# Gate stage reworked to run in place in PSUM, with its credits and the stores to the residual stream moved

A Trainium2 kernel in raw Bass, reviewed for correctness before it was run.

## The reference

~~~python
import math
import jax, jax.numpy as jnp
from jax import lax
import numpy as np
D_MODEL = 1024
BATCH = 1
SEQ = 512
DEPTH = 2
CHUNK = 64
N_MIXERS = 2
N_A = (DEPTH + 1) // 2
N_B = DEPTH // 2
N_HEADS_A = 16
HEAD_DIM_A = D_MODEL // N_HEADS_A
Q_BLOCK = 128
D_RNN = D_MODEL
N_BLOCKS_B = 8
BLOCK_B = D_RNN // N_BLOCKS_B
CONV_B = 4
LRU_C = 8.0
D_FF = 2816
CONV_F = 3
D_PLE = 256
LN_EPS = 1e-5
ALPHA = (2.0 * DEPTH) ** 0.25
BETA = (8.0 * DEPTH) ** -0.25
kernel_name = "fox_rglru_deepnorm_convffn_hybrid"
def layer_norm(x, g, b):
    xf = x.astype(jnp.float32)
    mu = jnp.mean(xf, axis=-1, keepdims=True)
    xc = xf - mu
    var = jnp.mean(xc * xc, axis=-1, keepdims=True)
    y = xc * lax.rsqrt(var + LN_EPS) * g.astype(jnp.float32) + b.astype(jnp.float32)
    return y.astype(x.dtype)
def causal_dwconv(x, w, b):
    k, c = w.shape
    y = lax.conv_general_dilated(
        x, w[:, None, :].astype(x.dtype), window_strides=(1,), padding=[(k - 1, 0)],
        dimension_numbers=("NWC", "WIO", "NWC"), feature_group_count=c)
    return y + b.astype(x.dtype)
def forgetting_attention(x, w_in, b_f, w_out):
    bsz, s, _ = x.shape
    h, dh = N_HEADS_A, HEAD_DIM_A
    proj = x @ w_in
    q, k, v, fg = jnp.split(proj, [D_MODEL, 2 * D_MODEL, 3 * D_MODEL], axis=-1)
    q = q.reshape(bsz, s, h, dh).transpose(0, 2, 1, 3)
    k = k.reshape(bsz, s, h, dh).transpose(0, 2, 1, 3)
    v = v.reshape(bsz, s, h, dh).transpose(0, 2, 1, 3)
    log_f = jax.nn.log_sigmoid((fg + b_f).astype(jnp.float32))
    c = jnp.cumsum(log_f, axis=1).transpose(0, 2, 1)
    n_blk = s // Q_BLOCK
    qb = q.reshape(bsz, h, n_blk, Q_BLOCK, dh).transpose(2, 0, 1, 3, 4)
    cb = c.reshape(bsz, h, n_blk, Q_BLOCK).transpose(2, 0, 1, 3)
    pos_k = jnp.arange(s)
    scale = 1.0 / math.sqrt(dh)
    def one_block(args):
        q_i, c_i, i = args
        logits = jnp.einsum("bhqd,bhkd->bhqk", q_i, k).astype(jnp.float32) * scale
        logits = logits + c_i[..., None] - c[:, :, None, :]
        pos_q = i * Q_BLOCK + jnp.arange(Q_BLOCK)
        mask = pos_k[None, :] <= pos_q[:, None]
        logits = jnp.where(mask, logits, -jnp.inf)
        probs = jax.nn.softmax(logits, axis=-1)
        return jnp.einsum("bhqk,bhkd->bhqd", probs.astype(v.dtype), v)
    o = lax.map(one_block, (qb, cb, jnp.arange(n_blk)))
    o = o.transpose(1, 0, 3, 2, 4).reshape(bsz, s, D_MODEL)
    return o @ w_out
def rglru_block(x, w_in, conv_w, conv_b, w_a, b_a, w_i, b_i, lam, w_out):
    bsz, s, _ = x.shape
    proj = x @ w_in
    xb, gb = jnp.split(proj, [D_RNN], axis=-1)
    xb = causal_dwconv(xb, conv_w, conv_b)
    xh = xb.reshape(bsz, s, N_BLOCKS_B, BLOCK_B)
    r = jax.nn.sigmoid(jnp.einsum("bsnc,ncd->bsnd", xh, w_a) + b_a).reshape(bsz, s, D_RNN)
    ig = jax.nn.sigmoid(jnp.einsum("bsnc,ncd->bsnd", xh, w_i) + b_i).reshape(bsz, s, D_RNN)
    log_a = -LRU_C * r.astype(jnp.float32) * jax.nn.softplus(-lam.astype(jnp.float32))
    a = jnp.exp(log_a)
    mult = jnp.sqrt(-jnp.expm1(2.0 * log_a))
    u = mult * (ig * xb).astype(jnp.float32)
    def combine(left, right):
        a1, b1 = left
        a2, b2 = right
        return a1 * a2, a2 * b1 + b2
    _, hseq = lax.associative_scan(combine, (a, u), axis=1)
    y = hseq.astype(x.dtype) * jax.nn.gelu(gb)
    return y @ w_out
def conv_ffn(x, w_up, conv_w, conv_b, w_down):
    hdn = x @ w_up
    hdn = causal_dwconv(hdn, conv_w, conv_b)
    val, gate = jnp.split(hdn, [D_FF], axis=-1)
    return (jax.nn.gelu(gate) * val) @ w_down
def setup_inputs(seed: int = 0) -> dict:
    key = jax.random.key(seed)
    ks = jax.random.split(key, 32)
    f32 = jnp.float32
    nrm = lambda k, shape, sc: jax.random.normal(k, shape, f32) * sc
    x = nrm(ks[0], (BATCH, SEQ, D_MODEL), 1.0)
    p = nrm(ks[1], (DEPTH, BATCH, SEQ, D_PLE), 1.0)
    col_scale = jnp.concatenate([
        jnp.ones((2 * D_MODEL,), f32),
        jnp.full((D_MODEL,), BETA, f32),
        jnp.full((N_HEADS_A,), 0.1, f32)])
    a_w_in = nrm(ks[2], (N_A, D_MODEL, 3 * D_MODEL + N_HEADS_A), D_MODEL ** -0.5) * col_scale
    a_b_f = jnp.linspace(1.0, 6.0, N_HEADS_A, dtype=f32)[None, :] + nrm(ks[3], (N_A, N_HEADS_A), 0.1)
    a_w_out = nrm(ks[4], (N_A, D_MODEL, D_MODEL), D_MODEL ** -0.5 * BETA)
    b_w_in = nrm(ks[5], (N_B, D_MODEL, 2 * D_RNN), D_MODEL ** -0.5)
    b_conv_w = nrm(ks[6], (N_B, CONV_B, D_RNN), CONV_B ** -0.5)
    b_conv_b = nrm(ks[7], (N_B, D_RNN), 0.02)
    b_w_a = nrm(ks[8], (N_B, N_BLOCKS_B, BLOCK_B, BLOCK_B), BLOCK_B ** -0.5)
    b_b_a = nrm(ks[9], (N_B, N_BLOCKS_B, BLOCK_B), 0.02)
    b_w_i = nrm(ks[10], (N_B, N_BLOCKS_B, BLOCK_B, BLOCK_B), BLOCK_B ** -0.5)
    b_b_i = nrm(ks[11], (N_B, N_BLOCKS_B, BLOCK_B), 0.02)
    a_pow_c = jax.random.uniform(ks[12], (N_B, D_RNN), f32, 0.9, 0.999)
    a_base = a_pow_c ** (1.0 / LRU_C)
    b_lam = jnp.log(a_base) - jnp.log1p(-a_base)
    b_w_out = nrm(ks[13], (N_B, D_RNN, D_MODEL), D_RNN ** -0.5 * BETA)
    f_w_up = nrm(ks[14], (DEPTH, D_MODEL, 2 * D_FF), D_MODEL ** -0.5)
    f_conv_w = nrm(ks[15], (DEPTH, CONV_F, 2 * D_FF), CONV_F ** -0.5)
    f_conv_b = nrm(ks[16], (DEPTH, 2 * D_FF), 0.02)
    f_w_down = nrm(ks[17], (DEPTH, D_FF, D_MODEL), D_FF ** -0.5 * BETA)
    ln1_g = 1.0 + nrm(ks[18], (DEPTH, D_MODEL), 0.02)
    ln1_b = nrm(ks[19], (DEPTH, D_MODEL), 0.02)
    ln2_g = 1.0 + nrm(ks[20], (DEPTH, D_MODEL), 0.02)
    ln2_b = nrm(ks[21], (DEPTH, D_MODEL), 0.02)
    ple_w = nrm(ks[22], (DEPTH, D_PLE, D_MODEL), D_PLE ** -0.5 * BETA)
    ple_gate_w = nrm(ks[23], (DEPTH, D_MODEL, D_MODEL), D_MODEL ** -0.5)
    ple_gate_b = nrm(ks[24], (DEPTH, D_MODEL), 0.02)
    return {"x": x, "p": p,
            "a_w_in": a_w_in, "a_b_f": a_b_f, "a_w_out": a_w_out,
            "b_w_in": b_w_in, "b_conv_w": b_conv_w, "b_conv_b": b_conv_b,
            "b_w_a": b_w_a, "b_b_a": b_b_a, "b_w_i": b_w_i, "b_b_i": b_b_i,
            "b_lam": b_lam, "b_w_out": b_w_out,
            "f_w_up": f_w_up, "f_conv_w": f_conv_w, "f_conv_b": f_conv_b, "f_w_down": f_w_down,
            "ln1_g": ln1_g, "ln1_b": ln1_b, "ln2_g": ln2_g, "ln2_b": ln2_b,
            "ple_w": ple_w, "ple_gate_w": ple_gate_w, "ple_gate_b": ple_gate_b}
def reference(x, p, a_w_in, a_b_f, a_w_out,
              b_w_in, b_conv_w, b_conv_b, b_w_a, b_b_a, b_w_i, b_b_i, b_lam, b_w_out,
              f_w_up, f_conv_w, f_conv_b, f_w_down,
              ln1_g, ln1_b, ln2_g, ln2_b,
              ple_w, ple_gate_w, ple_gate_b):
    for i in range(DEPTH):
        j = i // N_MIXERS
        if i % N_MIXERS == 0:
            m = forgetting_attention(x, a_w_in[j], a_b_f[j], a_w_out[j])
        else:
            m = rglru_block(x, b_w_in[j], b_conv_w[j], b_conv_b[j], b_w_a[j], b_b_a[j],
                            b_w_i[j], b_b_i[j], b_lam[j], b_w_out[j])
        x = layer_norm(ALPHA * x + m, ln1_g[i], ln1_b[i])
        ff = conv_ffn(x, f_w_up[i], f_conv_w[i], f_conv_b[i], f_w_down[i])
        x = layer_norm(ALPHA * x + ff, ln2_g[i], ln2_b[i])
        gate = jax.nn.sigmoid(x @ ple_gate_w[i] + ple_gate_b[i])
        x = x + gate * (p[i] @ ple_w[i])
    return x
_drawn_inputs = setup_inputs
def setup_inputs(seed=0):
    import zlib
    import numpy as np
    out = dict(_drawn_inputs(seed))
    spreads = {}
    factors = {'b_conv_b': 2.724, 'b_b_a': 64.0, 'b_b_i': 52.981, 'f_conv_b': 6.27, 'ple_gate_b': 8.0}
    for name, (base, spread) in spreads.items():
        noise = np.random.default_rng([zlib.crc32(name.encode()), seed]).standard_normal(out[name].shape)
        drawn = base * np.exp(spread * noise) if base else spread * noise
        out[name] = __import__('jax').numpy.asarray(drawn.astype(out[name].dtype))
    for name, factor in factors.items():
        out[name] = (out[name] * factor).astype(out[name].dtype)
    return out
~~~

## The kernel before

This version passed the check below.

Parts that the change does not touch are left out, as marked.

~~~python
from contextlib import ExitStack
import concourse.bass as bass
from concourse import mybir
F32 = mybir.dt.float32
F32R = mybir.dt.float32r
BF16 = mybir.dt.bfloat16
ALU = mybir.AluOpType
ACT = mybir.ActivationFunctionType
AX_X = mybir.AxisListType.X
P = 128
SEQ = 512
D_MODEL = 1024
DEPTH = 2
HEADS = 16
HEAD_DIM = D_MODEL // HEADS
D_FF = 2816
D_PLE = 256
CONV_F = 3
CONV_B = 4
LN_EPS = 1e-5
ALPHA = (2.0 * DEPTH) ** 0.25
KT = D_MODEL // P
FT = D_FF // P
PAIRS = HEADS // 2
PLE_TILES = D_PLE // P
QT = SEQ // P
UNIT = KT * P
OUT_TOGETHER = 5
SHIFT_TILES = 3
SLOTS = 4
TURN_AT = 2
FIRST_AT = (1, 1, 4, 5, 6)
SECOND_AT = (0, 1, 3, 4, 5)
GATES_AT = (1, 4)
PARTS_AT = 4
PLE_AT = (1, 3)
EMB_READ = (0, 3, 5, 6, 7, 8, 8, 8, 8, 8)
MASKED = -3.0e38
LOG1P_TERMS = [1.0 / (2 * n + 1) for n in range(9)]
COLS = {}
# ... lines 41 to 51 left out
N_COLS = _columns()
# ... lines 53 to 87 left out
def hybrid_trunk_kernel(nc, xT, pT, w_square, w_down, w_forget, b_forget, w_lru, columns, outT):
    phases = plan()
    with ExitStack() as ctx:
        def sem(name):
            return ctx.enter_context(nc.semaphore(name))
        start = (nc.sbuf_base + 63) // 64 * 64
        size = 207 * 1024
        ctx.enter_context(nc.sbuf_tensor("arena", [P, size // 4], F32))
# ... lines 96 to 173 left out
        a = [next_at]
        next_hi = place("next_hi", [P, KT, SEQ], F32R, a)
        next_lo = place("next_lo", [P, KT, SEQ], F32R, a)
        banks = [ctx.enter_context(nc.psum_tensor(f"bank{n}", [P, SEQ], F32)) for n in range(8)]
        c_dram = nc.dram_tensor("forget_rows", (HEADS, 2, SEQ), F32, kind="Internal").ap()
# ... lines 179 to 183 left out
        consts_set = sem("consts_set")
        x_hi_ready, x_lo_ready = sem("x_hi_ready"), sem("x_lo_ready")
        mix_hi_ready, mix_lo_ready = sem("mix_hi_ready"), sem("mix_lo_ready")
        fg_done, fg_chan, fg_turned, fg_abs, fg_exp, fg_steps, fg_summed, fg_rows = (
            sem(n) for n in ("fg_done", "fg_chan", "fg_turned", "fg_abs", "fg_exp", "fg_steps", "fg_summed",
                             "fg_rows"))
        fg_stored, row_loaded = sem("fg_stored"), sem("row_loaded")
        q_read, q_ready, kv_read, k_ready = sem("q_read"), sem("q_ready"), sem("kv_read"), sem("k_ready")
        vt_done, vt_read = sem("vt_done"), sem("vt_read")
        s_done, max_ready, exp_ready, probs_ready = (sem("s_done"), sem("max_ready"), sem("exp_ready"),
                                                     sem("probs_ready"))
        pt_done, pt_read, pv_done = sem("pt_done"), sem("pt_read"), sem("pv_done")
        o_read = sem("o_read")
        tile_read = {n: sem(f"{n}_read") for n in phases if n not in ("qkv", "rgx", "rgg")}
        part_sum, shift_done, shift_ready, parts_ready, sum_ready, mean_done, var_done, var_ready = (
            sem(n) for n in ("part_sum", "shift_done", "shift_ready", "parts_ready", "sum_ready", "mean_done",
                             "var_done", "var_ready"))
        dev_ready, diag_ready, spread_done, scaled = (
            sem(n) for n in ("dev_ready", "diag_ready", "spread_done", "scaled"))
        dist_ready, square_done = sem("dist_ready"), sem("square_done")
        conv_first, conv_done, gelu_done, h_ready, h_hi_ready, h_lo_ready = (
            sem(n) for n in ("conv_first", "conv_done", "gelu_done", "h_ready", "h_hi_ready", "h_lo_ready"))
        p_loaded, p_hi_ready, p_lo_ready, gated, emb_added = (
            sem(n) for n in ("p_loaded", "p_hi_ready", "p_lo_ready", "gated", "emb_added"))
        lru_w_loaded = sem("lru_w_loaded")
        lam_exp, lam_abs = sem("lam_exp"), sem("lam_abs")
        rg_first, rg_conv, rg_gates, rg_sig, rg_input, rg_sqrt, rg_state, rg_gelu, rg_y = (
            sem(n) for n in ("rg_first", "rg_conv", "rg_gates", "rg_sig", "rg_input", "rg_sqrt", "rg_state",
                             "rg_gelu", "rg_y"))
        emb_done = sem("emb_done")
        stored = sem("stored")
        block = ctx.enter_context(nc.Block())
        def unit_start(widths, r):
            return sum(widths[:r % 3])
        def one(t, m):
            return t[:, m, :] if isinstance(m, int) else t[:, bass.ds(m, 1), :].rearrange("p a n -> p (a n)")
        def next_tiles(r):
            return ((), (0,), (1,), (2, 3))[r]
        @block.sync
        def _(sp):
            for n in range(KT // 4):
                sp.dma_start(x[:, 2 * n:2 * n + 2, :], xT[:, 2 * n:2 * n + 2, :]).then_inc(x_loaded[n], 16)
            square_first = [0]
            for name, ph in phases.items():
                base = square_first[0]
                n = len(ph.slots)
                with sp.Fori(0, ph.iters) as i:
                    for r, s in enumerate(ph.slots):
                        sp.wait_ge(unit_split, ph.slot_free(i, r))
                        w = ph.widths[r]
                        if name.startswith("down"):
                            c = unit_start(ph.widths, r)
                            src = w_down[bass.ds(i * (n // 3) + (int(name[-1]) * KT + r // 3), 1), :, c:c + w]
                        elif name in ("rgx", "rgg"):
                            at_unit = base + (r // 2) * 4 + r % 2 + (2 if name == "rgg" else 0)
                            src = w_square[bass.ds(i * 2 * n + at_unit, 1), :, :]
                        else:
                            src = w_square[bass.ds(i * n + (base + r), 1), :, :]
                        sp.dma_start(stage[:, s, 0:w],
                                     src.rearrange("a p n -> (a p) n")).then_inc(unit_loaded[s], 16)
                if name == "gate0":
                    sp.wait_ge(unit_used, phases["down0"].done(KT // 2 - 1, 5))
                    sp.dma_start(w_ai[:], w_lru.rearrange("m p n -> p m n")).then_inc(lru_w_loaded, 16)
                if name == "rgg":
                    square_first[0] += 2 * ph.iters * n
                elif name != "rgx" and not name.startswith("down"):
                    square_first[0] += ph.iters * n
            for m in range(KT):
                sp.wait_ge(emb_added, 4 + KT + m + 1)
                sp.dma_start(outT[m], x[:, m, :]).then_inc(stored, 16)
            sp.wait_ge(stored, 16 * KT)
        @block.gpsimd
        def _(pool):
            pool.sem_inc(unit_split, SLOTS)
            pool.memset(waiter[:], 0.0)
            pool.memset(shift_of[:], 1.0 / (SHIFT_TILES * P))
            pool.memset(mean_of[:], 1.0 / D_MODEL)
            pool.memset(less_shift[:], -1.0 / P)
            pool.memset(ident[:], 1.0)
            pool.memset(ident_bf[:], 1.0)
            pool.memset(mask_bf[:], 0.0)
            pool.memset(up_to[:], 1.0)
            pool.drain()
            pool.memset(q_a[HEAD_DIM:HEAD_DIM + 2, :, :].bitcast(F32), 1.0)
            pool.drain()
            for m in (ident, ident_bf):
                pool.affine_select(out=m[:], in_=m[:], compare_op=ALU.is_equal, fill=0.0, base=0,
                                   pattern=[[-1, P]], channel_multiplier=1)
            pool.affine_select(out=up_to[:, 0:P], in_=up_to[:, 0:P], compare_op=ALU.is_ge, fill=0.0, base=0,
                               pattern=[[1, P]], channel_multiplier=-1)
            pool.affine_select(out=mask_bf[:], in_=mask_bf[:], compare_op=ALU.is_ge, fill=MASKED, base=0,
                               pattern=[[-1, P]], channel_multiplier=1)
            pool.drain()
            pool.sem_inc(consts_set, 1)
            for ph in phases.values():
                with pool.Fori(0, ph.iters) as i:
                    for r, s in enumerate(ph.slots):
                        w = ph.widths[r]
                        pool.wait_ge(unit_loaded[s], ph.fills(i, r) * 16)
                        pool.wait_ge(unit_used, ph.slot_free(i, r))
                        pool.tensor_tensor(waiter[:], waiter[:], waiter[:], ALU.mult)
                        pool.drain()
                        pool.tensor_scalar(w_hi[:, s, 0:w], stage[:, s, 0:w], 1.0, 0.0, ALU.mult, ALU.add)
                        pool.drain()
                        pool.tensor_tensor(w_lo[:, s, 0:w], stage[:, s, 0:w], w_hi[:, s, 0:w].bitcast(F32),
                                           ALU.subtract).then_inc(unit_split, 1)
        @block.tensor
        def _(pe):
            pe.sem_inc(unit_used, SLOTS)
            def unit_ready(ph, i, r):
                pe.wait_ge(unit_split, ph.done(i, r))
            def three(out, s, c, m_hi, m_lo, first, last):
                pe.matmul(out, w_hi[:, s, c:c + P], m_hi, start=first, stop=False)
                pe.matmul(out, w_hi[:, s, c:c + P], m_lo, start=False, stop=False)
                return pe.matmul(out, w_lo[:, s, c:c + P], m_hi, start=False, stop=last)
            def whole_tile(ph, i, r, bank, hi, lo, beside={}):
                unit_ready(ph, i, r)
# ... lines 301 to 308 left out
            def token_sums(c, src, weights, start, stop):
                for t in range(QT):
                    mm = pe.matmul(banks[6][:, c + t:c + t + 1], src[:, t * P:(t + 1) * P], weights,
                                   start=start and t == 0, stop=stop, skip_group_check=True)
                return mm
            def norm_parts(n, step):
                if step == 0:
# ... lines 316 to 355 left out
            S_AT = [(3, 384), (4, 0), (3, 0), (2, 0)]
# ... lines 357 to 374 left out
            PT_AT = [(5, 0), (6, 0), (5, 0), (5, 256)]
# ... lines 376 to 403 left out
            def head(j, h, at):
# ... lines 405 to 410 left out
                return {k: (lambda todo=todo: [step() for step in todo]) for k, todo in beside.items()}
            pe.wait_ge(x_lo_ready, KT)
            project(0, 0, 0, {1: turn_forget})
            project(0, 1, 1, {3: sum_forget})
# ... lines 415 to 424 left out
            EARLY_OUT = [(k, r) for r in range(3) for k in range(KT - 1)]
# ... lines 426 to 441 left out
            def square_phase(name, hi, lo, hi_ready, lo_ready, count, together, wide, between=None,
# ... lines 443 to 449 left out
                for k, r, part in steps:
                    if (k, r) in started:
                        continue
                    if k == 0 and part == high:
                        unit_ready(ph, 0, r)
                        pe.wait_ge(tile_read[name], r + 1)
                        if bank_free is not None:
                            bank_free(r)
                    if (k, part) not in waited:
                        waited.add((k, part))
                        pe.wait_ge(hi_ready if part == high else lo_ready, count + k + 1)
                    s, c = ph.slots[r], k * P
                    if part == high:
# ... lines 463 to 470 left out
                with pe.Fori(1, ph.iters) as i:
                    for r in range(4):
                        pe.wait_ge(tile_read[name], i * 4 + (r + 1))
                        whole_tile(ph, i, r, r, hi, lo, beside_last if r == 3 else {})
            def down_tile(name, layer, i, half, beside={}):
                ph = phases[name]
                pe.wait_ge(tile_read[name], i * 2 + (half + 1))
                k = 0
                for part in range(3):
# ... lines 480 to 494 left out
            def ple_tiles(name, layer, a, b):
                ph = phases[name]
                for m in range(a, b):
# ... lines 498 to 501 left out
                    if m >= 4:
                        pe.wait_ge(tile_read[name], m - 3)
                    for k in range(PLE_TILES):
                        mm = three(banks[2 + m % 4][:], ph.slots[r], (c * 2 + k) * P, p_hi[:, k, :], p_lo[:, k, :],
# ... lines 506 to 510 left out
                if b == KT:
                    pe.wait_ge(tile_read[name], KT - 2)
            def rest_of_layer(layer):
                square_phase(f"out{layer}", mix_hi, mix_lo, mix_hi_ready, mix_lo_ready, layer * KT,
# ... lines 515 to 519 left out
                square_phase(f"up{layer}", x_hi, x_lo, x_hi_ready, x_lo_ready, (layer * 3 + 1) * KT, KT, 3)
                pe.wait_ge(tile_read[f"up{layer}"], 4 + 2 * FT - 2)
                down_rounds(f"down{layer}", layer, 0, KT // 4)
                norm_shift(2 * layer + 1)
# ... lines 524 to 546 left out
            def rg_tile(name, m, bank, beside={}):
                whole_tile(phases[name], m // 4, m % 4, bank, next_hi, next_lo, beside)
            pe.wait_ge(tile_read["gate0"], 4 + KT)
            pe.wait_ge(x_lo_ready, 3 * KT + 1)
            rg_tile("rgx", 0, 0, {k: (lambda k=k: pe.wait_ge(x_lo_ready, 3 * KT + k + 2)) for k in range(KT - 1)})
            rg_tile("rgx", 1, 1)
            pe.wait_ge(lru_w_loaded, 16)
# ... lines 554 to 562 left out
            for m in range(2, KT):
                if m < 6:
                    pe.wait_ge(rg_sig, KT - 1 if m < 4 else KT)
                    pe.wait_ge(rg_input, KT - 1 if m < 4 else KT)
                else:
                    pe.wait_ge(rg_state, m + 1)
# ... lines 569 to 571 left out
        def _(dve):
# ... lines 573 to 588 left out
            def norm_tile(n, m):
                xm = x[:, m, :]
                dve.tensor_tensor(dist[:, m % 2, :], xm, shift[:], ALU.subtract).then_inc(dist_ready, 1)
            def layer_norm(n, layer, g):
                def center(m):
# ... lines 594 to 602 left out
                dve.tensor_tensor(norm_stat[:, QT:2 * QT], banks[6][:, QT:2 * QT], norm_stat[:, 0:QT],
                                  ALU.subtract).then_inc(var_ready, 1)
                dve.wait_ge(dev_ready, n + 1)
                dve.reciprocal(norm_stat[:, 0:QT], norm_stat[:, QT:2 * QT])
# ... lines 607 to 614 left out
                for m in range(KT + 1):
# ... lines 616 to 619 left out
                    if m > 0:
                        dve.wait_ge(x_hi_ready, (x_round[0] * KT) + m)
                        dve.tensor_tensor(x_lo[:, m - 1, :], x[:, m - 1, :], x_hi[:, m - 1, :].bitcast(F32),
                                          ALU.subtract).then_inc(x_lo_ready, 1)
                    if m + 4 < KT:
                        center(m + 4)
# ... lines 626 to 628 left out
            def residual_phase(name, n, per_round, units):
                ph = phases[name]
                def residual(i, r, add_from, add_to):
# ... lines 632 to 634 left out
                    dve.scalar_tensor_tensor(xm, xm, ALPHA, banks[r][:], ALU.mult,
                                             ALU.add).then_inc(tile_read[name], 1)
                    dve.drain()
                    if add_from is not None:
# ... lines 639 to 665 left out
            for m in range(KT):
                dve.wait_ge(x_hi_ready, m + 1)
                dve.tensor_tensor(x_lo[:, m, :], x[:, m, :], x_hi[:, m, :].bitcast(F32),
                                  ALU.subtract).then_inc(x_lo_ready, 1)
            x_round[0] = 1
            dve.wait_ge(fg_done, 1)
            dve.tensor_scalar(z_chan[:], banks[5][0:HEADS, :], bf[:, 0:1], None, ALU.add).then_inc(fg_chan, 1)
            z, e, r0, r1, acc, minus_log = (fg[:, n, :] for n in range(6))
            dve.wait_ge(fg_turned, 1)
# ... lines 675 to 680 left out
            dve.drain()
            dve.scalar_tensor_tensor(minus_log, acc, 2.0, z, ALU.mult, ALU.add).then_inc(fg_steps, 1)
            lz, le, l0, l1, l2 = (lam4[:, n, :] for n in range(5))
            c = COLS["rg_lam"]
# ... lines 685 to 718 left out
            def normalise(j, h):
# ... lines 720 to 726 left out
                dve.drain()
                dve.sem_inc(probs_ready, 1)
            def mixed(j):
                dve.wait_ge(mix_hi_ready, j + 1)
                lo = mix_lo[:, bass.ds(j, 1), :].rearrange("p a n -> p (a n)")
                hi = mix_hi[:, bass.ds(j, 1), :].rearrange("p a n -> p (a n)")
                dve.tensor_tensor(lo, banks[7][:], hi.bitcast(F32), ALU.subtract)
                dve.drain()
                dve.sem_inc(mix_lo_ready, 1)
                dve.sem_inc(o_read, 1)
            dve.sem_inc(o_read, 1)
            queries(0, False)
            dve.wait_ge(fg_summed, 1)
            dve.tensor_copy(c_rows[:, 0, :], banks[7][0:HEADS, :])
            dve.drain()
            dve.tensor_tensor(c_rows[:, 1, :], banks[7][0:HEADS, :], c_rows[:, 0, :].bitcast(F32),
                              ALU.subtract).then_inc(fg_rows, 1)
            keys_low(0)
            dve.wait_ge(lam_exp, 1)
            log1p_twice(l0, le, l1, l1, l2)
            dve.tensor_scalar(lz, lz, 0.0, 4.0, ALU.max, ALU.mult)
            dve.drain()
            dve.scalar_tensor_tensor(lam4[:, 5, :], l2, 8.0, lz, ALU.mult, ALU.add)
            dve.drain()
            dve.tensor_scalar(lz, lam4[:, 5, :], -2.0, None, ALU.mult).then_inc(lam_abs, 1)
# ... lines 752 to 765 left out
            def conv_ffn(layer):
                name = f"up{layer}"
                base = COLS["conv", layer]
                with dve.Fori(0, FT // 2) as i:
                    for half in range(2):
                        for part in (1, 0):
                            r = half * 2 + part
                            c = (i * 4 + r) * (CONV_F + 1) + base
                            t = tmp[:, r, :]
                            dve.wait_ge(conv_first, layer * 2 * FT + i * 4 + (half * 2 + (2 - part)))
                            dve.scalar_tensor_tensor(t[:, 1:SEQ], banks[r][:, 0:SEQ - 1], cols[:, bass.ds(c + 1, 1)],
                                                     t[:, 1:SEQ], ALU.mult, ALU.add)
                            dve.drain()
                            dve.scalar_tensor_tensor(t[:, 2:SEQ], banks[r][:, 0:SEQ - 2], cols[:, bass.ds(c, 1)],
                                                     t[:, 2:SEQ], ALU.mult, ALU.add).then_inc(conv_done, 1)
                            dve.wait_ge(conv_done, layer * 2 * FT + i * 4 + (half * 2 + (2 - part)))
                        dve.sem_inc(tile_read[name], 2)
                        n = layer * FT + i * 2 + (half + 1)
                        dve.wait_ge(gelu_done, n)
                        dve.tensor_tensor(tmp[:, half * 2, :], tmp[:, half * 2, :], tmp[:, half * 2 + 1, :],
                                          ALU.mult).then_inc(h_ready, 1)
                        dve.wait_ge(h_hi_ready, n)
                        lo = h_lo[:, bass.ds(i * 2 + half, 1), :].rearrange("p a n -> p (a n)")
                        hi = h_hi[:, bass.ds(i * 2 + half, 1), :].rearrange("p a n -> p (a n)")
                        dve.tensor_tensor(lo, tmp[:, half * 2, :], hi.bitcast(F32), ALU.subtract)\
                            .then_inc(h_lo_ready, 1)
            def embed(layer):
                for k in range(PLE_TILES):
                    dve.wait_ge(p_hi_ready, layer * 2 + k + 1)
                    dve.tensor_tensor(p_lo[:, k, :], p_in[:, k, :], p_hi[:, k, :].bitcast(F32),
                                      ALU.subtract).then_inc(p_lo_ready, 1)
            def gate(layer):
                last = layer == DEPTH - 1
                with dve.Fori(0, 2) as i:
                    for r in range(4):
                        m = i * 4 + r
                        xm = x[:, bass.ds(m, 1), :].rearrange("p a n -> p (a n)")
                        dve.wait_ge(gated, i * 4 + (layer * KT + r + 1))
                        dve.tensor_tensor(tmp[:, r, :], tmp[:, r, :],
                                          emb[:, bass.ds(m, 1), :].rearrange("p a n -> p (a n)"), ALU.mult)
                        dve.drain()
                        dve.tensor_tensor(xm, xm, tmp[:, r, :], ALU.add).then_inc(emb_added, 1)
                        dve.drain()
                        if not last:
                            for m in next_tiles(r):
                                dve.wait_ge(x_hi_ready, i * 4 + (x_round[0] * KT + m + 1))
                                dve.tensor_tensor(one(next_lo, i * 4 + m), one(x, i * 4 + m),
                                                  one(next_hi, i * 4 + m).bitcast(F32),
                                                  ALU.subtract).then_inc(x_lo_ready, 1)
                x_round[0] += not last
            def rest_of_layer(layer):
                residual_phase(f"out{layer}", 2 * layer, 4, 1)
                dve.sem_inc(tile_read[f"up{layer}"], 4)
                layer_norm(2 * layer, layer, "ln1_g")
                dve.sem_inc(tile_read[f"down{layer}"], 2)
                conv_ffn(layer)
                embed(layer)
                residual_phase(f"down{layer}", 2 * layer + 1, 2, 3)
                layer_norm(2 * layer + 1, layer, "ln2_g")
                gate(layer)
            dve.sem_inc(h_lo_ready, 2)
            dve.sem_inc(emb_added, 4)
            for layer in range(DEPTH):
                dve.sem_inc(tile_read[f"out{layer}"], 4)
            rest_of_layer(0)
            def rg_convolve(m):
                c = m * (CONV_B + 1) + COLS["rg_conv"]
                dve.wait_ge(rg_first, m + 1)
                for lag in range(1, CONV_B):
                    dve.scalar_tensor_tensor(conv_x[:, m % 4, lag:SEQ], banks[m % 2][:, 0:SEQ - lag],
                                             cols[:, c + CONV_B - 1 - lag:c + CONV_B - lag],
                                             conv_x[:, m % 4, lag:SEQ], ALU.mult, ALU.add)
                    dve.drain()
                dve.sem_inc(rg_conv, 1)
            def rg_gated_input(m):
                dve.wait_ge(rg_sig, m + 1)
                dve.tensor_tensor(drive[:, m % 2, :], banks[3 + 2 * (m % 2)][:], conv_x[:, m % 4, :],
                                  ALU.mult).then_inc(rg_input, 1)
            def rg_scan(m):
                dve.wait_ge(rg_sqrt, m + 1)
                half_t = banks[6 + m % 2][:]
                dve.scalar_tensor_tensor(half_t, decay[:, m % 2, :], 1.0, half_t, ALU.add, ALU.mult)
                dve.drain()
                dve.tensor_tensor(half_t, half_t, drive[:, m % 2, :], ALU.mult)
                dve.drain()
                dve.tensor_tensor_scan(state[:, m, :], decay[:, m % 2, :], half_t, 0.0, ALU.mult,
                                       ALU.add).then_inc(rg_state, 1)
            def rg_output(m):
                dve.wait_ge(rg_gelu, m + 1)
                dve.wait_ge(rg_state, m + 1)
                dve.tensor_tensor(banks[m][:], state[:, m, :], banks[m][:], ALU.mult).then_inc(rg_y, 1)
            def rg_low(m):
                dve.wait_ge(mix_hi_ready, m + 1 + KT)
                dve.tensor_tensor(mix_lo[:, m, :], banks[m][:], mix_hi[:, m, :].bitcast(F32),
                                  ALU.subtract).then_inc(mix_lo_ready, 1)
            for m in range(4):
                rg_convolve(m)
# ... lines 863 to 889 left out
        def _(act):
            def norm_squares(n):
                act.wait_ge(shift_done, n + 1)
                act.copy(shift[:], banks[6][:]).then_inc(shift_ready, 1)
                for m in range(KT):
                    act.wait_ge(dist_ready, n * KT + m + 1)
                    act.activation(dist[:, m % 2, :], dist[:, m % 2, :], ACT.Square).then_inc(square_done, 1)
            def layer_norm(n, layer, b, beside=None):
                act.wait_ge(var_ready, n + 1)
                act.activation(norm_stat[:, QT:2 * QT], norm_stat[:, QT:2 * QT], ACT.Sqrt,
                               bias=LN_EPS).then_inc(dev_ready, 1)
                if beside is not None:
                    beside(-1)
                for m in range(KT):
# ... lines 904 to 906 left out
                    act.activation(x[:, m, :], x[:, m, :], ACT.Identity,
                                   bias=cols[:, c:c + 1]).then_inc(x_hi_ready, 1)
                    if beside is not None:
                        beside(m)
            act.dma_start(wf[:], w_forget).then_inc(fg_w_loaded, 16)
# ... lines 912 to 915 left out
            for m in range(KT):
                if m % 2 == 0:
                    act.wait_ge(x_loaded[m // 2], 16)
                act.copy(x_hi[:, m, :], x[:, m, :]).then_inc(x_hi_ready, 1)
            act.wait_ge(fg_abs, 1)
            act.activation(fg[:, 1, :], fg[:, 1, :], ACT.Exp, scale=-1.0).then_inc(fg_exp, 1)
# ... lines 922 to 927 left out
            def keys(j, scored):
# ... lines 929 to 934 left out
                for to in (k_a, k_b):
                    for h in range(2):
                        act.copy(to[0:HEAD_DIM, h, :], banks[1][h * HEAD_DIM:(h + 1) * HEAD_DIM, :])
                act.drain()
                act.sem_inc(kv_read, 1)
            def values(j, turned):
                act.wait_ge(unit_used, phases["qkv"].done(j, 2))
                if turned:
                    act.wait_ge(vt_done, j)
                act.copy(v_chan[:], banks[0][:]).then_inc(kv_read, 1)
            def token_values(j):
                act.wait_ge(vt_done, j + 1)
                act.copy(v_tok[:].rearrange("p t c -> p (t c)"), banks[7][:]).then_inc(vt_read, 1)
            def exponentials(j, h, weighed):
                if weighed:
                    act.wait_ge(pt_done, j * 6 - (3 - h * 3))
                for n, (t, (bank, c)) in enumerate(((3, (2, 0)), (2, (3, 0)), (0, (3, 384)), (1, (4, 0)))):
                    act.wait_ge(max_ready, j * 8 + (h * 4 + max(n + 1, 3 if n in (1, 2) else 0)))
                    a0, w = t * (t + 1) // 2 * P, (t + 1) * P
                    act.activation(probs[:, h, a0:a0 + w], banks[bank][:, c:c + w], ACT.Exp,
                                   bias=stat[:, h, t:t + 1], accum_out=stat[:, h, 4 + t:5 + t])
                    act.drain()
                    act.sem_inc(exp_ready, 1)
            def turned_probs(j, h, weighed):
                for step, (bank, a0, w) in enumerate(((5, 0, 512), (6, 512, 384), (5, 896, 384))):
                    act.wait_ge(pt_done, j * 6 + (h * 3 + step + 1))
                    if step == 0 and weighed:
                        act.wait_ge(pv_done, j * 2 + h)
                    act.copy(probs_t[:, a0:a0 + w], banks[bank][:, 0:w]).then_inc(pt_read, 1)
            def outputs(j):
                act.wait_ge(pv_done, j * 2 + 2)
                act.copy(mix_hi[:, bass.ds(j, 1), :].rearrange("p a n -> p (a n)"), banks[7][:])\
                    .then_inc(mix_hi_ready, 1)
            def attend(j, j_next, project_it, first):
                exponentials(j, 0, not first)
                token_values(j)
                exponentials(j, 1, not first)
                turned_probs(j, 0, not first)
                if project_it:
                    keys(j_next, True)
                turned_probs(j, 1, True)
                outputs(j)
                if project_it:
                    values(j_next, True)
            act.sem_inc(pt_read, 1)
            act.sem_inc(exp_ready, 1)
            keys(0, False)
            values(0, False)
# ... lines 983 to 986 left out
            def conv_ffn(layer):
                name = f"up{layer}"
                base = COLS["conv", layer]
                with act.Fori(0, FT // 2) as i:
                    for half in range(2):
                        act.wait_ge(unit_used, phases[name].done(i, half * 2 + 1))
                        act.wait_ge(h_lo_ready, i * 2 + (layer * FT + half + 1))
                        for part in (1, 0):
                            r = half * 2 + part
                            c = (i * 4 + r) * (CONV_F + 1) + base
                            act.activation(tmp[:, r, :], banks[r][:], ACT.Identity, bias=cols[:, bass.ds(c + 3, 1)],
                                           scale=cols[:, bass.ds(c + 2, 1)]).then_inc(conv_first, 1)
                        act.wait_ge(conv_done, i * 4 + (layer * 2 * FT + half * 2 + 1))
                        act.activation(tmp[:, half * 2 + 1, :], tmp[:, half * 2 + 1, :],
                                       ACT.Gelu_apprx_tanh).then_inc(gelu_done, 1)
                        act.wait_ge(h_ready, i * 2 + (layer * FT + half + 1))
                        act.copy(h_hi[:, bass.ds(i * 2 + half, 1), :].rearrange("p a n -> p (a n)"),
                                 tmp[:, half * 2, :]).then_inc(h_hi_ready, 1)
            def embedding_input(layer):
                act.wait_ge(unit_used, phases[f"up{layer}"].done(2 * FT // 4 - 1, 3))
                act.wait_ge(h_lo_ready, layer * FT + 2 + FT)
                act.dma_start(p_in[:], pT[layer]).then_inc(p_loaded, 16)
                act.wait_ge(p_loaded, 16 * (layer + 1))
                for k in range(PLE_TILES):
                    act.copy(p_hi[:, k, :], p_in[:, k, :]).then_inc(p_hi_ready, 1)
            def embedding(layer, a, b):
                for m in range(a, b):
                    act.wait_ge(emb_done, layer * KT + m + 1)
                    act.copy(emb[:, m, :], banks[2 + m % 4][:]).then_inc(tile_read[f"ple{layer}"], 1)
            def gate(layer):
                name = f"gate{layer}"
                with act.Fori(0, 2) as i:
                    for r in range(4):
                        act.wait_ge(unit_used, phases[name].done(i, r))
                        act.wait_ge(emb_added, i * 4 + (layer * KT + r + 1))
                        act.activation(tmp[:, r, :], banks[r][:], ACT.Sigmoid,
                                       bias=cols[:, bass.ds(i * 4 + (COLS["gate_b", layer] + r), 1)])\
                            .then_inc(gated, 1)
                        act.drain()
                        act.sem_inc(tile_read[name], 1)
                        if layer < DEPTH - 1:
                            for m in next_tiles(r):
                                act.wait_ge(emb_added, i * 4 + (4 + layer * KT + m + 1))
                                act.copy(one(next_hi, i * 4 + m), one(x, i * 4 + m)).then_inc(x_hi_ready, 1)
            def rest_of_layer(layer):
                norm_squares(2 * layer)
                layer_norm(2 * layer, layer, "ln1_b")
                conv_ffn(layer)
                embedding_input(layer)
                norm_squares(2 * layer + 1)
                act.sem_inc(tile_read[f"gate{layer}"], 4)
                layer_norm(2 * layer + 1, layer, "ln2_b",
                           lambda m: embedding(layer, EMB_READ[m + 1], EMB_READ[m + 2]))
                gate(layer)
            rest_of_layer(0)
            act.wait_ge(lam_abs, 2)
            def rg_conv_first(m):
                c = m * (CONV_B + 1) + COLS["rg_conv"]
                act.wait_ge(unit_used, phases["rgx"].done(m // 4, m % 4))
                if m >= 4:
                    act.wait_ge(rg_input, m - 3)
                act.activation(conv_x[:, m % 4, :], banks[m % 2][:], ACT.Identity,
                               bias=cols[:, c + CONV_B:c + CONV_B + 1],
                               scale=cols[:, c + CONV_B - 1:c + CONV_B]).then_inc(rg_first, 1)
            def rg_sigmoids(m):
                c = COLS["rg_ba"] + m
                d = COLS["rg_bi"] + m
                act.wait_ge(rg_gates, m + 1)
                act.activation(gate_r[:, m % 2, :], banks[2 + 2 * (m % 2)][:], ACT.Sigmoid, bias=cols[:, c:c + 1])
                act.activation(banks[3 + 2 * (m % 2)][:], banks[3 + 2 * (m % 2)][:], ACT.Sigmoid,
                               bias=cols[:, d:d + 1])
                act.drain()
                act.sem_inc(rg_sig, 1)
            def rg_decays(m):
                if m >= 2:
# ... lines 1062 to 1072 left out
            def rg_high(m):
                act.wait_ge(rg_y, m + 1)
                act.copy(mix_hi[:, m, :], banks[m][:]).then_inc(mix_hi_ready, 1)
            for m in range(4):
                rg_conv_first(m)
# ... lines 1078 to 1091 left out
def _tiles(w):
    k, n = w.shape[0] // P, w.shape[1] // P
    return w.reshape(k, P, n, P).transpose(2, 1, 0, 3).reshape(n, P, k * P)
def _per_channel(v):
    return v.reshape(-1, P).T
def kernel(**inputs):
    import numpy as np
# ... lines 1099 to 1104 left out
    def rest(layer):
# ... lines 1106 to 1108 left out
        out += [np.concatenate([ple[4 * n + c] for c in range(4)], axis=1) for n in range(2)]
        return out + list(_tiles(g["ple_gate_w"][layer]))
    square += rest(0)
    rg = _tiles(g["b_w_in"][0])
# ... lines 1113 to 1137 left out
    ins = [nc.dram_tensor(n, a.shape, F32, kind="ExternalInput").ap() for n, a in arrays.items()]
    out = nc.dram_tensor("outT", (KT, P, SEQ), F32, kind="ExternalOutput").ap()
# ... lines 1140 to 1143 left out
~~~

## The change

The gate stage no longer stages its sigmoid in `tmp`. ScalarE writes the sigmoid back into the matmul's bank, and VectorE multiplies by the embedding and adds `x` in that same bank. In layer 0 the sum goes straight from the bank to `next_hi` and `next_lo`, tile by tile instead of one tile behind, and ScalarE then copies it into `x` and frees the bank. In the last layer VectorE writes `x` itself and frees the bank. The four starting credits on `emb_added`, which guarded `tmp`, are dropped.

~~~diff
--- before.py
+++ after.py
@@ -216,10 +216,8 @@
         def unit_start(widths, r):
             return sum(widths[:r % 3])
         def one(t, m):
             return t[:, m, :] if isinstance(m, int) else t[:, bass.ds(m, 1), :].rearrange("p a n -> p (a n)")
-        def next_tiles(r):
-            return ((), (0,), (1,), (2, 3))[r]
         @block.sync
         def _(sp):
             for n in range(KT // 4):
                 sp.dma_start(x[:, 2 * n:2 * n + 2, :], xT[:, 2 * n:2 * n + 2, :]).then_inc(x_loaded[n], 16)
@@ -248,9 +246,9 @@
                     square_first[0] += 2 * ph.iters * n
                 elif name != "rgx" and not name.startswith("down"):
                     square_first[0] += ph.iters * n
             for m in range(KT):
-                sp.wait_ge(emb_added, 4 + KT + m + 1)
+                sp.wait_ge(emb_added, KT + m + 1)
                 sp.dma_start(outT[m], x[:, m, :]).then_inc(stored, 16)
             sp.wait_ge(stored, 16 * KT)
         @block.gpsimd
         def _(pool):
@@ -794,25 +792,27 @@
                     dve.wait_ge(p_hi_ready, layer * 2 + k + 1)
                     dve.tensor_tensor(p_lo[:, k, :], p_in[:, k, :], p_hi[:, k, :].bitcast(F32),
                                       ALU.subtract).then_inc(p_lo_ready, 1)
             def gate(layer):
+                name = f"gate{layer}"
                 last = layer == DEPTH - 1
                 with dve.Fori(0, 2) as i:
                     for r in range(4):
                         m = i * 4 + r
                         xm = x[:, bass.ds(m, 1), :].rearrange("p a n -> p (a n)")
+                        gate_bank = banks[r][:]
                         dve.wait_ge(gated, i * 4 + (layer * KT + r + 1))
-                        dve.tensor_tensor(tmp[:, r, :], tmp[:, r, :],
+                        dve.tensor_tensor(gate_bank, gate_bank,
                                           emb[:, bass.ds(m, 1), :].rearrange("p a n -> p (a n)"), ALU.mult)
                         dve.drain()
-                        dve.tensor_tensor(xm, xm, tmp[:, r, :], ALU.add).then_inc(emb_added, 1)
+                        dve.tensor_tensor(xm if last else gate_bank, gate_bank, xm, ALU.add).then_inc(emb_added, 1)
+                        if not last:
+                            dve.wait_ge(x_hi_ready, i * 4 + (x_round[0] * KT + r + 1))
+                            dve.tensor_tensor(one(next_lo, m), gate_bank, one(next_hi, m).bitcast(F32),
+                                              ALU.subtract).then_inc(x_lo_ready, 1)
                         dve.drain()
-                        if not last:
-                            for m in next_tiles(r):
-                                dve.wait_ge(x_hi_ready, i * 4 + (x_round[0] * KT + m + 1))
-                                dve.tensor_tensor(one(next_lo, i * 4 + m), one(x, i * 4 + m),
-                                                  one(next_hi, i * 4 + m).bitcast(F32),
-                                                  ALU.subtract).then_inc(x_lo_ready, 1)
+                        if last:
+                            dve.sem_inc(tile_read[name], 1)
                 x_round[0] += not last
             def rest_of_layer(layer):
                 residual_phase(f"out{layer}", 2 * layer, 4, 1)
                 dve.sem_inc(tile_read[f"up{layer}"], 4)
@@ -823,9 +823,8 @@
                 residual_phase(f"down{layer}", 2 * layer + 1, 2, 3)
                 layer_norm(2 * layer + 1, layer, "ln2_g")
                 gate(layer)
             dve.sem_inc(h_lo_ready, 2)
-            dve.sem_inc(emb_added, 4)
             for layer in range(DEPTH):
                 dve.sem_inc(tile_read[f"out{layer}"], 4)
             rest_of_layer(0)
             def rg_convolve(m):
@@ -1017,18 +1016,16 @@
                 name = f"gate{layer}"
                 with act.Fori(0, 2) as i:
                     for r in range(4):
                         act.wait_ge(unit_used, phases[name].done(i, r))
-                        act.wait_ge(emb_added, i * 4 + (layer * KT + r + 1))
-                        act.activation(tmp[:, r, :], banks[r][:], ACT.Sigmoid,
+                        act.activation(banks[r][:], banks[r][:], ACT.Sigmoid,
                                        bias=cols[:, bass.ds(i * 4 + (COLS["gate_b", layer] + r), 1)])\
                             .then_inc(gated, 1)
-                        act.drain()
-                        act.sem_inc(tile_read[name], 1)
                         if layer < DEPTH - 1:
-                            for m in next_tiles(r):
-                                act.wait_ge(emb_added, i * 4 + (4 + layer * KT + m + 1))
-                                act.copy(one(next_hi, i * 4 + m), one(x, i * 4 + m)).then_inc(x_hi_ready, 1)
+                            act.wait_ge(emb_added, i * 4 + (layer * KT + r + 1))
+                            act.copy(one(next_hi, i * 4 + r), banks[r][:]).then_inc(x_hi_ready, 1)
+                            act.wait_ge(x_lo_ready, i * 4 + (3 * KT + r + 1))
+                            act.copy(one(x, i * 4 + r), banks[r][:]).then_inc(tile_read[name], 1)
             def rest_of_layer(layer):
                 norm_squares(2 * layer)
                 layer_norm(2 * layer, layer, "ln1_b")
                 conv_ffn(layer)
~~~

## The check

The check is the build for the chip, then a run in the instruction-level simulator with its race detector on. The run must end, and the outputs must be finite and agree with the reference within bounds. The ways it can end:

A. it passes
B. a data race: two accesses to the same memory (SBUF, PSUM or DRAM) that nothing orders, a PSUM bank conflict among them
C. a semaphore race: a wait that different increments can meet, or an increment or clear that is not ordered with a wait and can change what the wait sees
D. deadlock or hang: instructions wait on each other for ever, whether the build finds the cycle, the simulator stops, or the run times out
E. NaN or inf turns up in an output or on the way
F. wrong values: finite, but they differ from the reference by more than the check allows
G. a read of memory that was never written or still holds another tile's data, or an access out of bounds
H. the build refuses the kernel: no space, an operand or instruction that the hardware rules do not allow, or a check of the builder such as low-precision accumulation
I. the chip stops the program with an error

## The review, before the run

**Bank r, layer 0.** The chain for one tile is:
- PE fills the bank, and ScalarE waits `unit_used ... done(i, r)`.
- The sigmoid is written in place and raises `gated`.
- VectorE multiplies, drains, adds and raises `emb_added`.
- ScalarE copies to `next_hi` and raises `x_hi_ready`.
- VectorE subtracts and raises `x_lo_ready`.
- ScalarE copies to `x` and raises `tile_read`.

Every change of engine passes a semaphore attached to the producing instruction, so no two engines are on one bank at once. PE refills the bank only at `i * 4 + (r + 1)`. With four credits, that needs the `x` copy of tile r from the first trip. That copy follows VectorE's last read through `x_lo_ready`.

**Bank r, last layer.** VectorE adds into `xm`, drains, then does `dve.sem_inc(tile_read[name], 1)`. ScalarE has only the sigmoid, which precedes `gated`. This is safe.

**Counts.**
- `gated`: `i * 4 + layer * KT + r + 1`, one increment per tile. This matches.
- `emb_added`: 8 per layer and no credits. ScalarE waits for 1..8 in layer 0. SP waits for `KT + m + 1`, which is 9..16. The visible uses agree, and the old tmp-reuse wait is gone with its credits.
- `x_hi_ready`: 8 initially and 8 per norm, so 24 before gate 0. `x_round[0]` should be 3 there, since the PE side also uses `3 * KT + 1`. VectorE waits for 25..32, and ScalarE increments in that order.
- `x_lo_ready`: ScalarE waits for `i * 4 + (3 * KT + r + 1)`, again 25..32. The hard-coded 3 is reached only for layer 0.
- `tile_read["gate0"]`: 4 + 8 = 12, which meets PE's `4 + KT`.

**Two engines on `tile_read["gate1"]`.** This place deserves the least trust. ScalarE gives four credits in `act.sem_inc(tile_read[f"gate{layer}"], 4)`, and VectorE gives the other eight. If the two were unordered, a wait for 5 could be met by different mixtures. VectorE's first increment follows `gated`, which ScalarE raises after its credits in program order. PE's waits for 1..4 are therefore met by the credits. Its waits for 5..8 need exactly one more VectorE increment each. The order is fixed.

**`x` now written by ScalarE in layer 0.** VectorE's read of tile m ends before `emb_added`, so the overwrite is safe. The next reader is VectorE in the `out1` residual. PE waits `tile_read["gate0"]` at 12 before `rgx`, so every `x` copy has landed before `rgx`, and `out1` comes after it. VectorE cannot read the `out1` banks before PE finishes them, so the order carries over.

**`next_hi` written earlier.** The old code also wrote tile m only after tile m's `emb_added`, so any overlay with `emb` keeps its guard. `x_hi` and `x_lo` are still being read by PE in the second trip, and the old code already wrote `next` during that time. ScalarE has read all eight embedding tiles before the gate, so the PLE operands are finished with.

**Deadlock.** Within a tile, ScalarE and VectorE alternate and each wait is met by the other's preceding step. PE depends only on tiles from the previous trip. There is no cycle.

**Same-engine hazards.** The multiply and add are separated by a drain. The add and subtract are separated by the round trip through ScalarE.

**Operand rules.** Each VectorE instruction has one PSUM input and one SBUF input, within the limit of one PSUM tensor input on the Trainium skill page "PSUM — Partial Sum Buffer". All writes to the banks are fp32. ScalarE and VectorE writes do not change the written-bits; a later `start` matmul overwrites the data. The rg code already runs a sigmoid in place in a bank.

**Numerics.** The product and the sum are the same in fp32. `next_hi`, `next_lo` and `x` all come from the same bank value. `next_lo` keeps its F32R destination and the `bitcast(F32)` on the high part.

**Remaining doubt.** Some lines are not shown. A hidden wait on `emb_added` that still counts the four credits could hang, but the credits served only the `tmp` slots. An overlay of `tmp` gets easier, since the gate no longer uses it.

Chances: A 87%, B 4%, C 4%, D 2%, E 0.5%, F 1%, G 0.5%, H 0.5%, I 0.5%.

Forecast: A

## The result

The version passed the check.

## An earlier try

An earlier version of this change failed with a data race:

~~~text
PsumBankConflict: PSUM bank conflict (core 0): DVE READ(bank0) and the earlier Activation READ(bank0) both use PSUM bank 0, partitions 0-31, and nothing orders them: the earlier instruction is Activation instruction #346 and engine DVE is only synchronized with Activation instructions through #345. Two engines may not access one 2048-byte PSUM bank within the same 32-partition quadrant at the same time, reads included and whether or not their bytes overlap (here partitions 0-127 on Activation and 0-127 on DVE): the bank is one single-ported RAM per partition and the hardware does not arbitrate. On trn2 the NEFF runs to completion and NRT reports TRAINIUM_NC_ERROR_TYPE_PSUM_COLLISION (NRT_EXEC_COMPLETED_WITH_ERR, code 1004), a colliding read can return corrupted data and a colliding Activation or DVE write is mostly dropped; measured for every pairing of a PE write, an Activation read or write and a DVE read or write in one block, clean across quadrants and across banks. Order the two with a semaphore wait, or put them on different banks. (neuron-cc's scheduler fences such pairs, in a pass concourse does not run; Tile serializes the accesses to each PSUM bank.)
[cut]
~~~

From that version to this one:

~~~diff
--- before.py
+++ after.py
@@ -197,20 +197,20 @@
         tile_read = {n: sem(f"{n}_read") for n in phases if n not in ("qkv", "rgx", "rgg")}
         part_sum, shift_done, shift_ready, parts_ready, sum_ready, mean_done, var_done, var_ready = (
             sem(n) for n in ("part_sum", "shift_done", "shift_ready", "parts_ready", "sum_ready", "mean_done",
                              "var_done", "var_ready"))
         dev_ready, diag_ready, spread_done, scaled = (
             sem(n) for n in ("dev_ready", "diag_ready", "spread_done", "scaled"))
         dist_ready, square_done = sem("dist_ready"), sem("square_done")
         conv_first, conv_done, gelu_done, h_ready, h_hi_ready, h_lo_ready = (
             sem(n) for n in ("conv_first", "conv_done", "gelu_done", "h_ready", "h_hi_ready", "h_lo_ready"))
-        p_loaded, p_hi_ready, p_lo_ready, gated, emb_added, x_kept = (
-            sem(n) for n in ("p_loaded", "p_hi_ready", "p_lo_ready", "gated", "emb_added", "x_kept"))
+        p_loaded, p_hi_ready, p_lo_ready, gated, emb_added = (
+            sem(n) for n in ("p_loaded", "p_hi_ready", "p_lo_ready", "gated", "emb_added"))
         lru_w_loaded = sem("lru_w_loaded")
         lam_exp, lam_abs = sem("lam_exp"), sem("lam_abs")
         rg_first, rg_conv, rg_gates, rg_sig, rg_input, rg_sqrt, rg_state, rg_gelu, rg_y = (
             sem(n) for n in ("rg_first", "rg_conv", "rg_gates", "rg_sig", "rg_input", "rg_sqrt", "rg_state",
                              "rg_gelu", "rg_y"))
         emb_done = sem("emb_done")
         stored = sem("stored")
         block = ctx.enter_context(nc.Block())
         def unit_start(widths, r):
@@ -803,21 +803,21 @@
                         dve.wait_ge(gated, i * 4 + (layer * KT + r + 1))
                         dve.tensor_tensor(gate_bank, gate_bank,
                                           emb[:, bass.ds(m, 1), :].rearrange("p a n -> p (a n)"), ALU.mult)
                         dve.drain()
                         dve.tensor_tensor(xm if last else gate_bank, gate_bank, xm, ALU.add).then_inc(emb_added, 1)
                         if not last:
                             dve.wait_ge(x_hi_ready, i * 4 + (x_round[0] * KT + r + 1))
                             dve.tensor_tensor(one(next_lo, m), gate_bank, one(next_hi, m).bitcast(F32),
                                               ALU.subtract).then_inc(x_lo_ready, 1)
-                            dve.wait_ge(x_kept, i * 4 + (r + 1))
                         dve.drain()
-                        dve.sem_inc(tile_read[name], 1)
+                        if last:
+                            dve.sem_inc(tile_read[name], 1)
                 x_round[0] += not last
             def rest_of_layer(layer):
                 residual_phase(f"out{layer}", 2 * layer, 4, 1)
                 dve.sem_inc(tile_read[f"up{layer}"], 4)
                 layer_norm(2 * layer, layer, "ln1_g")
                 dve.sem_inc(tile_read[f"down{layer}"], 2)
                 conv_ffn(layer)
                 embed(layer)
                 residual_phase(f"down{layer}", 2 * layer + 1, 2, 3)
@@ -1017,19 +1017,20 @@
                 with act.Fori(0, 2) as i:
                     for r in range(4):
                         act.wait_ge(unit_used, phases[name].done(i, r))
                         act.activation(banks[r][:], banks[r][:], ACT.Sigmoid,
                                        bias=cols[:, bass.ds(i * 4 + (COLS["gate_b", layer] + r), 1)])\
                             .then_inc(gated, 1)
                         if layer < DEPTH - 1:
                             act.wait_ge(emb_added, i * 4 + (layer * KT + r + 1))
                             act.copy(one(next_hi, i * 4 + r), banks[r][:]).then_inc(x_hi_ready, 1)
-                            act.copy(one(x, i * 4 + r), banks[r][:]).then_inc(x_kept, 1)
+                            act.wait_ge(x_lo_ready, i * 4 + (3 * KT + r + 1))
+                            act.copy(one(x, i * 4 + r), banks[r][:]).then_inc(tile_read[name], 1)
             def rest_of_layer(layer):
                 norm_squares(2 * layer)
                 layer_norm(2 * layer, layer, "ln1_b")
                 conv_ffn(layer)
                 embedding_input(layer)
                 norm_squares(2 * layer + 1)
                 act.sem_inc(tile_read[f"gate{layer}"], 4)
                 layer_norm(2 * layer + 1, layer, "ln2_b",
                            lambda m: embedding(layer, EMB_READ[m + 1], EMB_READ[m + 2]))
~~~

## Which parts matter

Each of these was run through the same check:

- the change without its part at lines 252 to 252 (from `sp.wait_ge(emb_added, 4 + KT + m + 1)`) of the kernel before: deadlocked ("DeadlockException: Deadlock detected! / simulate(): machine quiescent with 5 timeline(s) still parked — deadlock: /   core 0 I-682: parked on SemWait { wait: SyncWait { sync_type: semaphore, id: 175, ant_name: Some("emb_added"), wait_mode: sem_ge_imm, wait_value: Some(17), wait_reg: None }, receive_overhead_ns: 0 }")

## Why

**Two readers of one bank in layer 0.** After VectorE's add, three instructions read bank r: ScalarE's copy to `next_hi`, VectorE's subtract into `next_lo`, and ScalarE's copy to `x`. The first raises `x_hi_ready`, and the subtract waits for it. What orders the third is the new line `act.wait_ge(x_lo_ready, i * 4 + (3 * KT + r + 1))`.

The earlier try lacked that wait. ScalarE went from the `next_hi` copy straight on to the `x` copy, while `x_hi_ready` had already released VectorE's subtract. The tool reported `DVE READ(bank0)` against an `Activation READ(bank0)`, with VectorE synchronized "only" through the Activation instruction before it. That fits the `x` copy directly following the `next_hi` copy. Two reads were enough, and no value had to change. The old `x_kept` wait stood after the subtract, so it protected the refill but not the subtract itself.

**The threshold.** `x_lo_ready` gets 8 increments at the start and 8 in each of layer 0's two norms, so it stands at 24 when the gate's first subtract comes. The waits run from 25 to 32, one per tile. A base of `2 * KT` would already be met at the first tile and would bring back the unordered pair (not run).

**Release of the bank.** `tile_read["gate0"]` is now raised by the `x` copy, the last reader. PE's refill in the second trip waits for `i * 4 + (r + 1)`. With four credits, that value for i = 1 needs the `x` copy of tile r from the first trip. Had VectorE raised it after the subtract with no `x_kept` wait, PE could write a bank that ScalarE was still copying (not run).

In the last layer VectorE's add into `xm` is the last read, and the drain precedes `dve.sem_inc(tile_read[name], 1)`.

**Credits on `emb_added`.** The gates make 8 increments per layer, 16 in all. The removed `dve.sem_inc(emb_added, 4)` had raised the total to 20, and the store waits carried the same 4.

The run that kept `sp.wait_ge(emb_added, 4 + KT + m + 1)` parked on a wait for 17, which is m = 4: 4 + 8 + 4 + 1. That waiter is SP's final store loop. The only instructions that could raise the semaphore are VectorE's gate adds, and all 16 have run by then, so nothing is left to raise it. The first four waits, 13 to 16, can be met.

The opposite slip is keeping the credits while lowering the waits. ScalarE's copy to `next_hi` could then pass its wait before the add (not run).

**`x` written by another engine.** VectorE reads `xm` before it raises `emb_added`, and ScalarE's copy to `x` comes after that. PE waits `tile_read["gate0"]` at `4 + KT`, that is 12, before `rgx`, so all eight copies are done before the second layer's matmuls.

**Operands.** Each VectorE instruction here has one PSUM tensor input and one in SBUF. The add's operand order changed but its value did not, and the subtract uses the same fp32 sum as the `next_hi` copy.

**Not settled.** The earlier try and the left-out part test only the `x_lo_ready` wait and SP's store wait. The release order, the two engines on `tile_read["gate1"]` and the overlay of `next_hi` rest on reading the code and on the pass.

## On a chip

The pass covers ordering as the simulator models it; no chip run is shown, so the speed of working in place in the bank and the hardware's own sigmoid values remain open. The Trainium skill page "ScalarE: Activation LUTs" says the functions are table fits with error budgets, 40 ULP for sigmoid.

## The review in hindsight

The review forecast A, and the version passed. The deciding step was the six-link chain for bank r, which put VectorE's subtract and `x_lo_ready` ahead of ScalarE's copy to `x`, together with the count that `x_lo_ready` waits run from 25 to 32. That is the order whose absence gave the earlier try its bank conflict. The review's `emb_added` total of 16 against SP's waits of 9 to 16 was also borne out: leaving SP's wait at its old value deadlocked on 17.

One real weakness is the ranking. It gave least trust to the two engines raising `tile_read["gate1"]`. The place where the earlier try had failed was the pair of reads of bank r in layer 0, held apart by a single wait. The review covered it with the chain, the sentence "That copy follows VectorE's last read through `x_lo_ready`" and the general "no two engines are on one bank at once", but did not say that two reads alone collide.

## What to carry to other kernels

When work moves from SBUF into a PSUM bank, list every reader of the bank and order the readers against each other as well as against the writers. Two engines reading the same bank and quadrant at once is a conflict, as the earlier try showed. Raise the release of the bank from its last reader. When starting credits are removed from a semaphore, recount every wait on it on every engine: one store wait left with the old offset of 4 was enough to deadlock.
